# A change to a kernel

A Trainium2 kernel in raw Bass. Each change is traced through the code before it is run; then its result is given, and at the end why.

## The inputs

From the reference program:

~~~python
D_MODEL = 1024
BATCH = 1
SEQ = 1024
DEPTH = 1
DEC_BATCH = 8
DEC_SEQ = 1
PAST_LEN = 8192
PAGE_SIZE = 128
CONV_WIDTH = 3
CONV_A_WIDTH = D_MODEL // 2
SSM_WIDTH = D_MODEL // 2
SSM_GROUP = 16
SSM_GROUPS = SSM_WIDTH // SSM_GROUP
SSM_STATE = 64
D_FF = 2816
PLE_DIM = 256
NORM_EPS = 1e-6
DT_MIN = 1e-3
DT_MAX = 1e-1
IN_PROJ_WIDTH = 3 * CONV_A_WIDTH + SSM_WIDTH + 2 * D_MODEL
SPLITS = (CONV_A_WIDTH, 2 * CONV_A_WIDTH, 3 * CONV_A_WIDTH,
          3 * CONV_A_WIDTH + SSM_WIDTH, 3 * CONV_A_WIDTH + SSM_WIDTH + D_MODEL)
kernel_name = "hybrid_shortconv_s5_convffn_step"
~~~

The reference program's inputs, by name, type and shape:

~~~text
x_prompt: float32 [1, 1024, 1024]
x_sample: float32 [8, 1, 1024]
p_prompt: float32 [1, 1, 1024, 256]
p_sample: float32 [1, 8, 1, 256]
state_conv_a: float32 [1, 8, 2, 512]
state_ssm_re: float32 [1, 8, 32, 64]
state_ssm_im: float32 [1, 8, 32, 64]
state_ffn_conv: float32 [1, 8, 2, 2816]
norm_mix: float32 [1, 1024]
w_in: float32 [1, 1024, 4096]
conv_a_w: float32 [1, 3, 512]
conv_a_b: float32 [1, 512]
w_out_a: float32 [1, 512, 1024]
log_dt: float32 [1, 32]
lam_re: float32 [1, 32, 64]
lam_im: float32 [1, 32, 64]
b_re: float32 [1, 32, 64, 16]
b_im: float32 [1, 32, 64, 16]
c_re: float32 [1, 32, 16, 64]
c_im: float32 [1, 32, 16, 64]
d_skip: float32 [1, 512]
w_glu_a: float32 [1, 512, 1024]
w_glu_b: float32 [1, 512, 1024]
w_o: float32 [1, 1024, 1024]
norm_ffn: float32 [1, 1024]
w_up: float32 [1, 1024, 5632]
ffn_conv_w: float32 [1, 3, 2816]
ffn_conv_b: float32 [1, 2816]
w_down: float32 [1, 2816, 1024]
norm_ple: float32 [1, 1024]
w_ple_gate: float32 [1, 1024, 1024]
w_ple: float32 [1, 256, 1024]
norm_final: float32 [1024]
~~~

## The kernel

This version passes the check below. Parts that the changes do not touch are left out, as marked.

~~~python
import math
from contextlib import ExitStack
import concourse.bass as bass
from concourse import mybir
F32 = mybir.dt.float32
F32R = mybir.dt.float32r
I32 = mybir.dt.int32
ALU = mybir.AluOpType
ACT = mybir.ActivationFunctionType
P = 128
D = 1024
SEQ = 1024
NB = 8
T = SEQ + NB
NCH = 3
TN = T // NCH
DT = D // P
# ... lines 18 to 20 left out
FT = FF // P
FP = FT // 2
# ... lines 23 to 29 left out
HG = 16
NS = 64
CH = 8
NC = SEQ // CH
NBLK = NC // CH
# ... lines 35 to 47 left out
K_MIX, K_FFN, K_PLE, K_CAW, K_CAB, K_DSK, K_FW, K_FB = 0, 8, 16, 24, 36, 40, 44, 110
NK1, NK2 = 44, 88
# ... lines 50 to 54 left out
N_A0, G_A0 = 64, 56
N_P6, G_P6 = 65, 57
N_END, G_END = N_P6 + 12 * (FP - 1), G_P6 + 4 * (FP - 1)
N_DOWN_END = N_END + 3
N_P7, G_P7 = N_DOWN_END + DT, G_END + 3
N_PW0, N_G1 = N_P7 + 1, N_P7 + 2
N_P7L, G_P7L = N_P7 + 4, G_P7 + 2
N_P8 = N_P7L + 12
M_VEC = 0
# ... lines 64 to 85 left out
        self.eng, self.sem, self.n, self.i, self.per = eng, sem, 0, None, 0
# ... lines 87 to 96 left out
def decoder_step(nc, a, out):
    ctx = ExitStack()
    with ctx:
        def sem(name):
            return ctx.enter_context(nc.semaphore(name))
        base = (nc.sbuf_base + 31) // 32 * 32
        TB4 = 4 * T
        A0 = base
        B0 = A0 + 16 * TB4
        C0 = B0 + 8 * TB4
        D0 = C0 + 8 * TB4
        E0 = D0 + 8 * TB4
        def at(name, shape, off, dt=F32):
            return nc.alloc_sbuf_tensor_at(name, shape, dt, offset=off)
        XH = at("XH", [P, DT * T], A0, F32R)
        XL = at("XL", [P, DT * T], A0 + 8 * TB4, F32R)
        XLo = A0 + 8 * TB4
        VA1 = at("VEC1", [NK1, P], XLo + 4 * (7 * T + UCOL[2]))
        VA2 = at("VEC2", [NK2, P], XLo + 4 * (7 * T + UCOL[2]) + 512)
        CN = at("CN", [P, 2, 4, 2, NS], E0 + TB4 + 24576 + TB4)
        CBN = at("CBN", [2 * NB, CA + FF], B0 + 16384)
# ... lines 118 to 125 stand in the diff
        BB = at("BB", [P, 2, NJ, HG], B0 + 16384 + 9216)
        VA = at("VA", [P, 2 * CT * T], B0, F32R)
        TL = at("TL", [P, DT * T], B0, F32R)
        GH = at("GH", [P, 2 * T], B0, F32R)
        GL = at("GL", [P, 2 * T], B0 + 2 * TB4, F32R)
        PH = at("PH", [P, PT * T], B0 + 4 * TB4, F32R)
        PL = at("PL", [P, PT * T], B0 + 6 * TB4, F32R)
        SST = at("SST", [NB + 1, 2 * NJ * P], B0)
# ... lines 134 to 153 left out
        DST = at("DST", [P, 2, D], C0 + 16384)
        PST = at("PST", [P, DT, PLE], C0 + 24576)
        PHW = at("PHW", [P, 2 * D], C0 + 24576, F32R)
        PLW = at("PLW", [P, 2 * D], C0 + 16384, F32R)
        OST = at("OST", [NB + 2, CA + FF], C0)
        XT = at("XT", [P, DT * T], D0)
# ... lines 160 to 169 left out
        RS = at("RS", [P, T], E0)
        W0 = E0 + TB4
        WST = at("WST", [P, 2, D], W0)
        WH = at("WH", [P, 2 * D], W0 + 8192, F32R)
        WL = at("WL", [P, 2 * D], W0 + 16384, F32R)
# ... lines 175 to 185 left out
        IDN = at("IDN", [P, P], k0)
        ONES = at("ONES", [P, P], k0 + 512)
        KV = at("KV", [P, NK1 + NK2], k0 + 1024)
# ... lines 189 to 194 left out
        SSQ = at("SSQ", [P, 2, 16], k0 + 5440 + 1024)
        YST = [at(f"YST{b}", [P, 2, UC], D0 + 30464 + 8 * UC * b) for b in range(2)]
        EP = at("EP", [P, 1], k0 + 6464 + 128)
        SSC = at("SSC", [P, 4], k0 + 6592 + 32)
        PS = ctx.enter_context(nc.psum_tensor("PS", [P, 8, 512], F32))
        xscr = nc.dram_tensor("xscr", [DT, P, T], F32, kind="Internal").ap()
        uscr = nc.dram_tensor("uscr", [CA, T], F32, kind="Internal").ap()
# ... lines 202 to 217 left out
        s_po = sem("s_po")
        s_ev = sem("s_ev")
        s_sq = sem("s_sq")
        s_acc = sem("s_acc")
        s_xt = sem("s_xt")
        s_xe = [sem("s_xe0"), sem("s_xe1")]
        s_xh1 = sem("s_xh1")
        s_xl1 = sem("s_xl1")
        s_xq = sem("s_xq")
        s_xs = sem("s_xs")
        s_rs = sem("s_rs")
        s_xh = sem("s_xh")
# ... lines 230 to 235 stand in the diff
        s_xr = [sem("s_xr0"), sem("s_xr1")]
        s_ang = sem("s_ang")
        s_sin = sem("s_sin")
        s_pow = sem("s_pow")
# ... lines 240 to 276 left out
        s_dh = sem("s_dh")
        s_dl = sem("s_dl")
# ... lines 279 to 282 left out
        s_gf = sem("s_gf")
# ... lines 284 to 299 left out
        s_so = sem("s_so")
        s_out = sem("s_out")
        block = ctx.enter_context(nc.Block())
        def set3(n):
            s = n % 2
# ... lines 305 to 310 stand in the diff
        def halves(t):
            return OUTT[t % NOUT][0:P if t < DT else NB, :].rearrange("p (a b) -> p a b", a=2)
        def token_sums(t):
            return PS[0:P if t < DT else NB, sums_bank(t // 3), 400 + t:401 + t]
# ... lines 315 to 317 left out
        LAST_COLS = [slice(UCOL[c], UCOL[c + 1]) for c in range(NCH)]
# ... lines 319 to 342 left out
        def _(sp):
# ... lines 344 to 352 left out
            def load(slot, src, tiles=DT, off=0):
                dst = WST[:, slot, off * P:(off + tiles) * P].rearrange("p (k n) -> p k n", n=P)
                sp.dma_start(dst, src).then_inc(s_stage[slot], 16)
# ... lines 356 to 386 left out
            for r in range(2):
                sp.wait_ge(s_xe[r], DT + 1)
# ... lines 389 to 393 left out
            def load_u(q, U):
                src = uscr[q * P:(q + 1) * P, :].rearrange("(g h) t -> h g t", h=HG)
                for r in range(CH):
                    i = CH - 1 - r
                    sp.dma_start(U[r * HG:(r + 1) * HG, :, NB:NB + NC], src[:, :, i * NC:(i + 1) * NC]).then_inc(s_ul[q], 16)
                sp.dma_start(U[0:HG, :, 0:NB], src[:, :, SEQ:T]).then_inc(s_ul[q], 16)
                sp.dma_start(U[P - HG:P, :, NB + NC:UW], src[:, :, SEQ:T]).then_inc(s_ul[q], 16)
# ... lines 401 to 460 left out
            def y_loads(i):
# ... lines 462 to 467 left out
                for g in range(8):
                    sp.dma_start(TA[g * HG:(g + 1) * HG, 0:SEQ].rearrange("h (i c) -> h i c", c=NC),
                                 yscr[i * 8 + g].rearrange("(i h) c -> h i c", h=HG)[:, :, 0:NC]).then_inc(s_yl, 16)
                    sp.dma_start(TA[g * HG:(g + 1) * HG, SEQ:T], yscr[i * 8 + g, 0:HG, NC:UC]).then_inc(s_yl, 16)
# ... lines 472 to 497 left out
            sp.wait_ge(s_po, N_P5 + DT)
            sp.dma_start(PST[:, :, :], a["p_prompt"][0, 0].rearrange("(t p) d -> p t d", p=P)).then_inc(s_p, 16)
            sp.dma_start(PSS[:, :], a["p_sample"][0, :, 0, :]).then_inc(s_p, 16)
            sp.dma_start(DST[:, :, :], wdn[:, 0:2, :]).then_inc(s_dst, 16)
            with sp.Fori(0, FP - 1) as p:
                for j, col in ((1, p * 2 + 1), (2, p * 2 + (FT + 1)), (3, p * 2 + 2), (4, p * 2 + (FT + 2))):
                    sp.wait_ge(s_wl, p * 4 + (G_P6 + j - 1))
                    load((G_P6 + j) % 2, tiles_of(wup, col))
                    if j == 3:
                        sp.wait_ge(s_dl, p + 1)
                        sp.dma_start(DST[:, :, :], wdn[:, bass.ds(p * 2 + 2, 2), :]).then_inc(s_dst, 16)
# ... lines 509 to 511 left out
            for m in range(2):
                sp.wait_ge(s_wl, G_P7 + m - 1)
                load((G_P7 + m) % 2, tiles_of(wgt, m))
                if m == 0:
                    sp.wait_ge(s_dl, FP)
                    sp.dma_start(DST[:, :, :], wpl).then_inc(s_dst, 16)
            def gate_load_p7(m):
# ... lines 519 to 524 stand in the diff
            sp.dma_start(out["conv_a_s"][0, :, 0, :], a["state_conv_a"][0, :, 1, :]).then_inc(s_so, 16)
            sp.dma_start(out["ffn_p"][0, 0], OST[0:2, CA:]).then_inc(s_so, 16)
            sp.dma_start(out["ffn_s"][0, :, 1, :], OST[2:2 + NB, CA:]).then_inc(s_so, 16)
            sp.dma_start(out["ffn_s"][0, :, 0, :], a["state_ffn_conv"][0, :, 1, :]).then_inc(s_so, 16)
            for c, part in enumerate(("re", "im")):
# ... lines 530 to 539 stand in the diff
                if t < DT:
                    sp.dma_start(out["y_prompt"][0, t * P:(t + 1) * P, :], OUTT[t % NOUT][:, :]).then_inc(s_or[t % NOUT], 16)
                else:
# ... lines 543 to 548 stand in the diff
            nc.gpsimd.memset(ONES[:, :], 1.0).then_inc(s_idn, 1)
            nc.gpsimd.memset(EP[:, :], EPS).then_inc(s_idn, 1)
            nc.gpsimd.memset(SSQ[:, :, :], 1.0).then_inc(s_idn, 1)
            pool.wait_ge(s_idn, 4)
            nc.gpsimd.affine_select(out=IDN[:, :], in_=IDN[:, :], compare_op=ALU.not_equal, fill=1.0, base=0,
                                    pattern=[[-1, P]], channel_multiplier=1).then_inc(s_idn, 1)
            def lo(g, slot, tiles=DT):
                pool.wait_ge(s_wh, g + 1)
                w = slice(slot * D, slot * D + tiles * P)
                nc.gpsimd.tensor_tensor(WL[:, w], WST[:, slot, 0:tiles * P], WH[:, w].bitcast(F32),
                                        ALU.subtract).then_inc(s_wl, 1)
            def add_squares(m, sq):
                pool.wait_ge(s_sq, m + 1)
                pool.wait_ge(s_acc, m + 1)
                nc.gpsimd.tensor_tensor(RS[:, :], RS[:, :], sq[:, :], ALU.add).then_inc(s_acc, 1)
# ... lines 564 to 591 left out
            nc.gpsimd.memset(RS[:, :], 0.0).then_inc(s_acc, 1)
# ... lines 593 to 596 left out
            def lo_down(p):
                pool.wait_ge(s_dh, p + 1)
                nc.gpsimd.tensor_tensor(DLW[:, :], DST[:, :, :].rearrange("p f n -> p (f n)"),
                                        DHW[:, :].bitcast(F32), ALU.subtract).then_inc(s_dl, 1)
# ... lines 601 to 611 left out
            for m in range(1, DT):
                pool.wait_ge(s_sq, DT + m)
                pool.wait_ge(s_acc, DT + m + 1)
                nc.gpsimd.tensor_tensor(RS[:, :], RS[:, :], SQ[m % 3][:, :], ALU.add).then_inc(s_acc, 1)
# ... lines 616 to 624 left out
        def _(act):
            own = _Steps(act, s_ac)
            copy = lambda o, i, f=ACT.Copy, **k: nc.scalar.activation(o, i, f, **k)
            def hi(g, slot, n_first, tiles=DT, i=None, per_trip=0):
                act.wait_ge(s_stage[slot], _stage_count(g, i, per_trip))
                if n_first is not None:
                    act.wait_ge(s_po, n_first)
                copy(WH[:, slot * D:slot * D + tiles * P], WST[:, slot, 0:tiles * P]).then_inc(s_wh, 1)
            def evict_misc(k, o, i, **kw):
                act.wait_ge(s_md, k + 1)
                copy(o, i, **kw).then_inc(s_mf, 1)
            def split_hi(count, xt, m, gain, sq, sums):
                if not isinstance(sums, int):
                    act.wait_ge(s_acc, sums)
                copy(tile(XH, m), xt, scale=gain).then_inc(s_xh, 1)
                if isinstance(sums, int):
                    act.wait_ge(s_acc, sums)
                copy(sq[:, :], xt, ACT.Square).then_inc(s_sq, 1)
            def rms(count, n):
                act.wait_ge(s_nm, count)
                copy(v3(RS[:, :]), set3(n + 1), ACT.Sqrt, bias=EP[:, :], scale=1.0 / D).then_inc(s_rt, 1)
            for k in range(len(XSTEPS) - 1):
                t0, t1 = XSTEPS[k:k + 2]
                src = a["x_prompt"][0, t0 * P:t1 * P, :].rearrange("(t p) d -> p t d", p=P)
                act.dma_start(XN[:, t0:t1, :], src).then_inc(s_x[k], 16)
            act.dma_start(XS[:, :], a["x_sample"][:, 0, :]).then_inc(s_x[-1], 16)
            X3 = XT[:, :].rearrange("p (m t) -> p m t", t=T)
# ... lines 652 to 658 stand in the diff
                for m in range(DT):
                    copy(tile(XH, m)[:, UCOL[c]:UCOL[c + 1]], tile(XT, m)[:, UCOL[c]:UCOL[c + 1]],
                         scale=KV[:, K_MIX + m:K_MIX + m + 1]).then_inc(s_xh1, 1)
            def squares(first, end):
                for t in range(first, end):
                    act.wait_ge(s_xt, 2 * t + 2)
                    rows, ssq = (XN[:, t, :], SSQ[:, 0, t:t + 1]) if t < DT else (XS[:, :], SSQ[0:NB, 0, t:t + 1])
                    copy(rows, rows, ACT.Square, accum_out=ssq).then_inc(s_xq, 1)
            def store_u(q):
                act.wait_ge(s_ev, N_U + q + 1)
                ut = (TA, TBf)[q % 2][:, 0:SEQ].rearrange("p (i c) -> p i c", i=CH)
                act.dma_start(uscr[q * P:(q + 1) * P, 0:SEQ].rearrange("p (i c) -> p i c", i=CH), ut).then_inc(s_us[q], 16)
                act.dma_start(uscr[q * P:(q + 1) * P, SEQ:T], US[:, q, :]).then_inc(s_us[q], 16)
            act.wait_ge(s_idn, 5)
            copy(SSC[:, 2:3], EP[:, :])
            x_evict(0)
# ... lines 675 to 681 stand in the diff
            squares(0, 2)
            for t in range(3, 6):
                x_evict(t)
            split_x(1)
# ... lines 686 to 691 left out
            copy(SSQ[:, 1, 0:DT + 1], SSQ[:, 0, 0:DT + 1], ACT.Sqrt, bias=EP[:, :], scale=1.0 / D).then_inc(s_xs, 1)
# ... lines 693 to 704 left out
            def raw_h(q):
                act.wait_ge(s_po, N_P2 + 3 * q + 1)
# ... lines 707 to 711 left out
            def tap(q):
# ... lines 713 to 717 left out
                copy(TA[:, :], TBf[:, :], ACT.Identity, scale=KV[:, K_CAW + 2 * CT + q:K_CAW + 2 * CT + q + 1],
                     bias=KV[:, K_CAB + q:K_CAB + q + 1]).then_inc(s_cb, 1)
# ... lines 720 to 785 left out
            def tiles_p3(i):
# ... lines 787 to 807 left out
                copy(TC[:, SEQ:T], TA[:, SEQ:T], ACT.Gelu_apprx_tanh).then_inc(s_yg, 1)
# ... lines 809 to 816 left out
            with act.Fori(0, 4) as i:
                for j in range(2):
# ... lines 819 to 823 left out
                    act.wait_ge(s_po, i * 6 + (n + 2))
# ... lines 825 to 836 left out
            def hi_down(p, n_before):
                act.wait_ge(s_dst, p * 16 + 16)
                act.wait_ge(s_po, n_before)
                copy(DHW[:, :], DST[:, :, :].rearrange("p f n -> p (f n)")).then_inc(s_dh, 1)
            def conv_tap(f):
                act.wait_ge(s_fi, f + 1)
                copy(TBf[:, :], TA[:, :], ACT.Identity, scale=KV[:, bass.ds(f + (K_FW + 2 * FT), 1)],
                     bias=KV[:, bass.ds(f + K_FB, 1)]).then_inc(s_fb, 1)
# ... lines 845 to 866 left out
            def p_hi(k):
                act.wait_ge(s_md, M_PT + k + 1)
                if k < 4:
                    kk, h = divmod(k, 2)
                    copy(PH[:, kk * T + 512 * h:kk * T + 512 * (h + 1)], bank(M_PT + k)[:, :]).then_inc(s_ph, 1)
                else:
                    copy(PH[:, :].rearrange("p (k t) -> p k t", t=T)[:, :, SEQ:T],
                         bank(M_PT + k)[:, 0:2 * NB].rearrange("p (k t) -> p k t", t=NB)).then_inc(s_ph, 1)
# ... lines 875 to 885 left out
            act.wait_ge(s_dst, FP * 16 + 16)
            copy(PHW[:, :], DST[:, :, :].rearrange("p f n -> p (f n)")).then_inc(s_dh, 1)
# ... lines 888 to 891 left out
            for m in range(DT):
                act.wait_ge(s_ev, N_DOWN_END + m + 1)
                copy(tile(XH, m), tile(XT, m), scale=KV[:, K_PLE + m:K_PLE + m + 1]).then_inc(s_xh, 1)
                if m >= 4:
                    act.wait_ge(s_acc, DT + m - 1)
                if m == 0:
                    copy(RS[:, :], tile(XT, m), ACT.Square).then_inc(s_acc, 1)
                else:
                    copy(SQ[m % 3][:, :], tile(XT, m), ACT.Square).then_inc(s_sq, 1)
            def states_out(k):
                if k < 7:
                    w = 512 if k < 6 else 256
                    evict_misc(M_OUT + k, OST[:, 512 * k:512 * k + w], bank(M_OUT + k)[0:NB + 2, 0:w])
                else:
                    evict_misc(M_OUT + k, SST[:, 512 * (k - 7):512 * (k - 6)], bank(M_OUT + k)[0:NB + 1, :])
# ... lines 907 to 921 stand in the diff
                copy(tile(XT, m), tile(XT, m), scale=GFC[:, m:m + 1]).then_inc(s_xg, 1)
            def last_gate(c):
                u = LAST_COLS[c]
                act.wait_ge(s_ta, c + 1)
                copy(TA[:, u], TA[:, u], ACT.Sigmoid).then_inc(s_tsg, 1)
            def last_squares(c):
# ... lines 928 to 931 left out
                copy(x7, x7, scale=GFC[:, DT - 1:DT]).then_inc(s_g8, 1)
            def token_roots(g):
                act.wait_ge(s_sm, g + 1)
                for t in range(3 * g, 3 * g + 3):
                    if t in (3 * g, DT):
                        k = min(3, DT - t) if t < DT else 1
                        w = P if t < DT else NB
                        last = copy(RT[0:w, 0, t:t + k], PS[0:w, sums_bank(g), 400 + t:400 + t + k], ACT.Sqrt,
                                    bias=EP[0:w, :], scale=1.0 / D)
                last.then_inc(s_ss, 1)
            def out_act(t):
                act.wait_ge(s_tt, t + 1)
                act.wait_ge(s_ri, t // 3 + 1)
                if t >= NOUT:
# ... lines 946 to 957 stand in the diff
            last_squares(0)
            last_gate(1)
            token_roots(0)
            last_squares(1)
            copy(RT[:, 0, 9:10], EP[:, :], ACT.Sigmoid)
            last_gate(2)
            copy(RT[:, 0, 10:11], EP[:, :], ACT.Sqrt)
# ... lines 965 to 972 left out
        def _(dve):
# ... lines 974 to 977 left out
            def exp_small(o, x, e1, e2, ei):
                link(ts_(x, x, -87.0, 88.0, ALU.max, ALU.min))
                link(ts_(e1, x, 1.0 / math.log(2.0), MAGIC, ALU.mult, ALU.add))
                link(ts_(e1, e1, MAGIC, None, ALU.subtract))
# ... lines 982 to 987 left out
                link(nc.vector.tensor_copy(ei, e1))
                link(stt(o, e2, 1.0, ei.bitcast(F32), ALU.add, ALU.mult))
            X3 = XT[:, :].rearrange("p (m t) -> p m t", t=T)
            def x_evict(t):
# ... lines 992 to 998 stand in the diff
                for m in range(DT):
                    u = slice(UCOL[c], UCOL[c + 1])
                    dve.wait_ge(s_xh1, DT * c + m + 1)
                    stt(tile(XL, m)[:, u], tile(XT, m)[:, u], KV[:, K_MIX + m:K_MIX + m + 1], tile(XH, m)[:, u].bitcast(F32),
                        ALU.mult, ALU.subtract).then_inc(s_xl1, 1)
            def ct_evict(c):
                dve.wait_ge(s_md, M_CT + c + 1)
                both = bank(M_CT + c)[:, :].rearrange("p (j two h) -> p two j h", two=2, h=HG)
                for two in range(2):
                    rows = slice(two * NS, two * NS + NS)
                    last = ts_(CTT[rows, c, :, :], both[rows, two], (1.0, -1.0)[c], None, ALU.mult)
                last.then_inc(s_mf, 1)
            def inverse_roots():
                dve.wait_ge(s_xs, 1)
                r = SSQ[:, 1, 0:DT + 1]
                nc.vector.reciprocal(r, r).then_inc(s_rs, 1)
# ... lines 1015 to 1033 left out
            dtb = DTM[:, :].unsqueeze(2).to_broadcast([NJ, 2, NS])
            lre, lim = LAM[:, 0, :], LAM[:, 1, :]
            half = "j (two p) -> j two p"
            two = lambda v: v.rearrange(half, two=2)
            link(tt(two(E3[:, :]), two(lim), dtb, ALU.mult))
            link(ts_(KF[:, 0, :], E3[:, :], 1.0 / (2 * math.pi), 0.25, ALU.mult, ALU.add))
# ... lines 1040 to 1045 stand in the diff
                    link(stt(dst, KF[:, c, :], -part, src, ALU.mult, ALU.add))
                    src = dst
            link(ts_(KF[:, 0, :], CS[:, 0, :], math.pi / 2, None, ALU.add))
# ... lines 1049 to 1055 stand in the diff
                dve.wait_ge(s_xh, count + 1)
                stt(tile(XL, m), xt, gain, tile(XH, m).bitcast(F32), ALU.mult, ALU.subtract).then_inc(s_xl, 1)
            def evict_u(q):
                n = N_U + q
                dve.wait_ge(s_po, n + 1)
# ... lines 1061 to 1064 left out
                tt(US[:, q, :], PS[:, 3 * (n % 2) + 2, SEQ - UCOL[2]:T - UCOL[2]], RS[:, SEQ:T], ALU.mult)
                o = (TA, TBf)[q % 2][:, 0:SEQ].rearrange("p (i k b) -> p i k b", i=CH, k=CH)
                last = None
                for c in range(NCH):
                    u0, u1 = UCOL[c], min(UCOL[c + 1], SEQ)
# ... lines 1070 to 1095 left out
            def cmul(dst, src, by, n):
# ... lines 1097 to 1099 left out
                tt(q1, rows(src, 0), b[0], ALU.mult).then_inc(s_dv, 1)
                link2(tt(q2, rows(src, 1), b[1], ALU.mult))
                link(tt(rows(dst, 0), q1, q2, ALU.subtract))
                tt(q1, rows(src, 0), b[1], ALU.mult).then_inc(s_dv, 1)
# ... lines 1104 to 1113 left out
            def recip(count):
                dve.wait_ge(s_rt, count)
                link(nc.vector.reciprocal(RS[:, :], RS[:, :]))
            def scaled(n, o, wait_n=None):
                dve.wait_ge(s_po, (n if wait_n is None else wait_n) + 1)
                tt(v3(o), set3(n), v3(RS[:, :]), ALU.mult).then_inc(s_ev, 1)
# ... lines 1120 to 1177 left out
            def scan_spread(q):
# ... lines 1179 to 1185 left out
                src = [blk[:, c, js, CH - 1, 0:NBLK - 1].unsqueeze(2).to_broadcast(shp) for c in range(2)]
# ... lines 1187 to 1208 left out
            def conv_c(q):
                n = N_P2 + 3 * q + 1
                dve.wait_ge(s_po, n + 1)
# ... lines 1212 to 1217 left out
            def conv_b(q):
# ... lines 1219 to 1221 left out
                dve.wait_ge(s_po, n + 1)
                tt(v3(TA[:, :]), set3(n), v3(TA[:, :]), ALU.mult).then_inc(s_ev, 1)
            def va_lo(q):
                dve.wait_ge(s_vh, q + 1)
                tt(tile(VA, VA_HI[q] + 1), TA[:, :], tile(VA, VA_HI[q]).bitcast(F32), ALU.subtract).then_inc(s_vl, 1)
# ... lines 1227 to 1258 left out
            nc.vector.tensor_copy(SSC[:, 0:1], EP[:, :]).then_inc(s_yl2, 1)
            with dve.Fori(0, 4) as i:
                own.enter(i, 2)
                for j in range(2):
# ... lines 1263 to 1272 left out
                    dve.wait_ge(s_po, i * 4 + (n + 2))
                    tt(v3(tf), set3(n + 1), v3(tf), ALU.mult).then_inc(s_ev, 1)
                dve.wait_ge(s_yg, i * 3 + 3)
                tt(tile(YGL, i), TC[:, :], tile(YGH, i).bitcast(F32), ALU.subtract).then_inc(s_yl2, 1)
                own.leave(4)
            dve.wait_ge(s_yl2, CT + 1)
            nc.vector.tensor_copy(SSC[:, 0:1], EP[:, :]).then_inc(s_tf, 1)
            nc.vector.tensor_copy(SSC[:, 1:2], EP[:, :]).then_inc(s_tl, 1)
            with dve.Fori(0, 4) as i:
                own.enter(i, 2)
                for j in range(2):
# ... lines 1284 to 1288 left out
                    dve.wait_ge(s_po, i * 6 + (n + 3))
# ... lines 1290 to 1295 left out
                    tt(tile(TL, m), TA[:, :], tile(TH, m).bitcast(F32), ALU.subtract).then_inc(s_tl, 1)
                own.leave(4)
            with dve.Fori(0, 4) as i:
                for j in range(2):
# ... lines 1300 to 1302 left out
                    dve.wait_ge(s_po, i * 2 + (n + 1))
# ... lines 1304 to 1306 left out
            def up_a(f, n, wait_n):
                dve.wait_ge(s_po, wait_n + 1)
                if not isinstance(f, int) or f:
                    dve.wait_ge(s_fc, f)
                tt(v3(TA[:, :]), set3(n), v3(RS[:, :]), ALU.mult).then_inc(s_ev, 1)
                dve.wait_ge(s_ev, wait_n + 1)
                nc.vector.tensor_copy(LAST[:, bass.ds(f + CT, 1), :].rearrange("p t n -> p (t n)"),
                                      TA[:, SEQ - 2:T]).then_inc(s_fi, 1)
# ... lines 1315 to 1317 left out
            def up_b(f, j, n, wait_n):
# ... lines 1319 to 1324 left out
                tt(tile(GL, j), TC[:, :], tile(GH, j).bitcast(F32), ALU.subtract).then_inc(s_gl, 1)
            def down(n, wait_n, ms):
                for m in ms:
                    dve.wait_ge(s_po, wait_n + (m + 1))
                    xm = v3(tile(XT, m))
                    tt(xm, set3(n + m), xm, ALU.add).then_inc(s_ev, 1)
            dve.wait_ge(s_acc, DT + 1)
            nc.vector.tensor_copy(SSC[:, 2:3], EP[:, :]).then_inc(s_gl, 1)
# ... lines 1333 to 1346 left out
            def p_lo(k):
                dve.wait_ge(s_ph, k + 1)
                if k < 4:
                    kk, h = divmod(k, 2)
                    w = slice(kk * T + 512 * h, kk * T + 512 * (h + 1))
                    tt(PL[:, w], bank(M_PT + k)[:, :], PH[:, w].bitcast(F32), ALU.subtract).then_inc(s_mf, 1)
                else:
                    w3 = lambda t: t.rearrange("p (k t) -> p k t", t=T)[:, :, SEQ:T]
                    tt(w3(PL[:, :]), bank(M_PT + k)[:, 0:2 * NB].rearrange("p (k t) -> p k t", t=NB),
                       w3(PH[:, :].bitcast(F32)), ALU.subtract).then_inc(s_mf, 1)
# ... lines 1357 to 1365 left out
            for c in range(NCH):
                u = slice(c * TN, (c + 1) * TN)
# ... lines 1368 to 1370 left out
                else:
                    dve.wait_ge(s_po, n + 1)
                tb = tt(TC[:, u], PS[:, 3 * (n % 2) + c, 0:TN], RS[:, u], ALU.mult)
                if c < NCH - 1:
                    link(tb)
                else:
                    tb.then_inc(s_ev, 1)
                    dve.wait_ge(s_ev, n + 1)
                dve.wait_ge(s_ge, FT)
# ... lines 1380 to 1394 stand in the diff
                dve.wait_ge(s_sp, m + 1)
                dve.wait_ge(s_po, wp + 1)
                if not isinstance(m, int) or m:
                    dve.wait_ge(s_xo, m)
# ... lines 1399 to 1401 left out
            ple(0, N_P7, N_PW0, N_P7, N_PW0)
            ple(1, N_G1, N_G1 + 1, N_G1, N_G1 + 1)
# ... lines 1404 to 1410 left out
            def last_scaled(c):
                u = LAST_COLS[c]
                dve.wait_ge(s_tg, c + 1)
                tt(TA[:, u], PS[:, 3 * (n % 2) + c, 0:u.stop - u.start], RS[:, u], ALU.mult).then_inc(s_ta, 1)
# ... lines 1415 to 1421 left out
            def inverse_token_roots(g):
                dve.wait_ge(s_ss, g + 1)
                if g < 2:
                    nc.vector.reciprocal(RT[:, 1, 3 * g:3 * g + 3], RT[:, 0, 3 * g:3 * g + 3]).then_inc(s_ri, 1)
                else:
                    nc.vector.reciprocal(RT[0:NB, 1, DT:DT + 1], RT[0:NB, 0, DT:DT + 1])
                    nc.vector.reciprocal(RT[:, 1, 6:DT], RT[:, 0, 6:DT]).then_inc(s_ri, 1)
            def out_dve(t):
# ... lines 1430 to 1434 left out
                ts_(halves(t), out_banks(t), RT[0:w, 1, t:t + 1], None, ALU.mult).then_inc(s_oe[0], 1)
# ... lines 1436 to 1449 left out
        def _(pe):
            mm, tr = nc.tensor.matmul, nc.tensor.transpose
            def product(n, wait_n, slot_off, ks, xh, xl, ready=None, wh=WH, wl=WL):
                if not isinstance(wait_n, int) or wait_n >= 2:
                    pe.wait_ge(s_ev, wait_n - 1)
                last = None
                for k in range(ks):
                    if ready is not None:
                        ready(k)
                    w = slice(slot_off + k * P, slot_off + (k + 1) * P)
                    for r, (ww, xx) in enumerate(((wh, xh), (wh, xl), (wl, xh))):
                        for c in range(NCH):
                            cols = slice(k * T + c * TN, k * T + (c + 1) * TN)
                            last = mm(PS[:, 3 * (n % 2) + c, 0:TN], ww[:, w], xx[:, cols],
                                      start=(k == 0 and r == 0), stop=(k == ks - 1 and r == 2))
                last.then_inc(s_po, 1)
            def group(g):
                pe.wait_ge(s_wl, g + 1)
            def misc(k):
                if k >= 2:
                    pe.wait_ge(s_mf, k - 1)
                return bank(k)
            def sum_squares(n, tiles):
                if n:
                    pe.wait_ge(s_ev, n)
                pe.wait_ge(s_acc, tiles)
                last = None
                for c in range(NCH):
                    last = mm(PS[:, 3 * ((n + 1) % 2) + c, 0:TN], ONES[:, :], RS[:, c * TN:(c + 1) * TN], start=True, stop=True)
# ... lines 1479 to 1495 stand in the diff
                if c == 0:
                    group(n)
                for k in range(DT):
                    if first:
                        pe.wait_ge(s_xl1, DT * c + k + 1)
                    ws = slice(n * D + k * P, n * D + (k + 1) * P)
                    for r, (ww, xx) in enumerate(((WH, XH), (WH, XL), (WL, XH))):
                        last = mm(PS[:, 3 * n + c, 0:w], ww[:, ws], xx[:, k * T + UCOL[c]:k * T + UCOL[c + 1]],
                                  start=(k == 0 and r == 0), stop=(k == DT - 1 and r == 2))
                if c == NCH - 1:
                    last.then_inc(s_po, 1)
            def u_product(q, between=None):
# ... lines 1508 to 1519 left out
                last.then_inc(s_po, 1)
            def rs_turns():
                pe.wait_ge(s_rs, 1)
                for b in range(2):
                    dst = misc(M_RS[b])
                    for t in range(4 * b, 4 * b + 4):
                        last = tr(dst[:, (t - 4 * b) * P:(t - 4 * b + 1) * P], SSQ[:, 1, t:t + 1].to_broadcast([P, P]), IDN[:, :])
                    if b == 1:
                        last = tr(PS[:, 2, 512 - NB:512], SSQ[0:NB, 1, DT:DT + 1].to_broadcast([NB, P]), IDN[0:NB, 0:NB])
                    last.then_inc(s_md, 1)
            pe.wait_ge(s_idn, 5)
# ... lines 1531 to 1537 stand in the diff
            for t in range(3, 6):
                x_turn(t)
            u_chunk(1, 0, False)
            u_chunk(0, 1, True)
            for t in range(6, 9):
                x_turn(t)
            pe.wait_ge(s_cn, 64)
            for r in range(2):
                pe.wait_ge(s_xe[r], DT + 1)
            for c in range(2):
                b = misc(M_CT + c)
                for e in range(4):
                    last = tr(b[:, e * P:(e + 1) * P], CN[:, c, e, :, :].rearrange("p two n -> p (two n)"), IDN[:, :])
# ... lines 1551 to 1646 left out
            def out_a(n, wait_n, g):
# ... lines 1648 to 1657 left out
                last.then_inc(s_po, 1)
            def gate(n, wait_n, g):
                group(g)
                product(n, wait_n, 0, DT, XH, XL)
# ... lines 1662 to 1675 left out
            def glu(n, wait_n, g):
                group(g)
                product(n + 1, wait_n + 1, D, CT, YGH, YGL, lambda k: pe.wait_ge(s_yl2, k + 2))
                product(n + 2, wait_n + 2, D + CT * P, CT, YGH, YGL)
# ... lines 1680 to 1688 left out
            with pe.Fori(0, 4) as i:
                for j in range(2):
                    group(i * 2 + (G_P5 + j))
                    product(N_P5 + j, i * 2 + (N_P5 + j), j * D, DT, TH, TL, lambda k: pe.wait_ge(s_tl, k + 2))
            group(G_A0)
            def product_lo_last(n, slot_off, count, tiles):
                pe.wait_ge(s_ev, n - 1)
                for lo in range(2):
# ... lines 1697 to 1703 stand in the diff
                                last = mm(PS[:, 3 * (n % 2) + c, 0:TN], ww[:, w], xx[:, k * T + c * TN:k * T + (c + 1) * TN],
                                          start=(k == 0 and lo == 0 and ww is WH), stop=(k == DT - 1 and lo == 1))
                last.then_inc(s_po, 1)
            product_lo_last(N_A0, 0, 0, DT + 1)
            rms_read(1)
            def down(n, wait_n, p):
                pe.wait_ge(s_dl, p + 1)
# ... lines 1711 to 1716 left out
            def down_out(n, wait_n, m, xh, xl, wh=DHW, wl=DLW, ready=None):
# ... lines 1718 to 1727 left out
                last.then_inc(s_po, 1)
            def product_columns(n, slot_off):
                pe.wait_ge(s_ev, n - 1)
                for c in range(NCH):
# ... lines 1732 to 1736 left out
                    last.then_inc(s_pc if c < NCH - 1 else s_po, 1)
            def down_columns(n):
                pe.wait_ge(s_gl, FT)
                for k in range(2):
                    for m in range(2):
# ... lines 1742 to 1750 left out
                        if k == 1:
                            last.then_inc(s_po, 1)
# ... lines 1753 to 1770 left out
            for j in range(3):
# ... lines 1772 to 1774 left out
                else:
                    product_columns(N_END + j, ((G_END + j) % 2) * D)
                for k in ((2, 3), (4,), ())[j]:
                    transpose_p(k)
            down(N_DOWN_END, N_DOWN_END, FP - 1)
            group(G_P7)
            product_lo_last(N_P7, 0, DT, 2 * DT + 1)
            def states_out(k):
                b = misc(M_OUT + k)
                if k < 7:
                    for t in range(4 * k, min(4 * k + 4, CT + FT)):
                        last = tr(b[0:NB + 2, (t - 4 * k) * P:(t - 4 * k + 1) * P], LAST[:, t, :], IDN[:, :])
                else:
                    for r in range(4):
# ... lines 1789 to 1808 stand in the diff
                w, u = UCOL[c + 1] - UCOL[c], UCOL[c]
                if c == 0:
                    pe.wait_ge(s_ev, n - 1)
                for k in range(DT):
                    ws = slice(D + k * P, D + (k + 1) * P)
                    for r, (ww, xx) in enumerate(((WH, XH), (WH, XL), (WL, XH))):
                        last = mm(PS[:, 3 * (n % 2) + c, 0:w], ww[:, ws], xx[:, k * T + u:k * T + u + w],
# ... lines 1816 to 1827 left out
            def square_sums(g):
                pe.wait_ge(s_qa, DT - 2)
                pe.wait_ge(s_q8, g + 1)
                for t in range(3 * g, 3 * g + 3):
                    cols = slice(t * P, min(t * P + P, T))
# ... lines 1833 to 1891 left out
~~~

## The check

Each version is built for the chip and then run in the instruction-level simulator with its race detector on. The run must end, and the outputs must be finite and agree with the reference within bounds. A version can fail by a data race, a semaphore race, a deadlock, NaN or inf, wrong values, a read of memory that it has not written, or a refusal by the build. The simulator fills memory that was never written with NaN and refuses most reads of bytes that still belong to an earlier tile. The race detector takes semaphore waits and drains, with what follows from them, as order. Queue order serves between TensorE's matmuls and transposes, except in the row-tile case below; on another engine it does not order a compute instruction's write after an earlier compute instruction's read, whatever the distance. It also counts as data races, when nothing orders them, two engines on one PSUM bank and 32-partition quadrant, reads included; two matmuls from different row tiles of one tiling mode into one bank and quadrant; and two Pool instructions in which different Q7 cores both read or both write the same 16 partitions, the cores being counted from each operand's start partition. A wait on an engine's compute instruction covers its earlier compute instructions. Most reads of SBUF or PSUM bytes last written under another tensor's name are refused, padding included.

## Change 1, to the kernel above

~~~diff
--- before.py
+++ after.py
@@ -118,8 +118,8 @@
         S0N = at("S0N", [NB, 2, NJ * P], B0)
         OUTT = [at(f"OUTT{i}", [P, D], (C0 + 4096 * i) if i < 4 else (B0 + 4096 * (i - 2))) for i in range(NOUT)]
         SQA = at("SQA", [P, T], B0)
-        GFC = at("GFC", [P, DT], B0 + TB4)
-        RT = at("RT", [P, 2, 12], B0 + TB4 + 32)
+        GFC = at("GFC", [P, DT], E0 + 4 * TB4 + 26144)
+        RT = at("RT", [P, 2, 12], E0 + 4 * TB4 + 26176)
         XN = at("XN", [P, DT, D], B0)
         W1T = at("W1T", [P, 2, NJ, CH * HG], B0)
         MT = at("MT", [P, NJ * (CH + 1) * HG], B0 + 16384)
@@ -230,6 +230,8 @@
         s_xl = sem("s_xl")
         s_nm = sem("s_nm")
         s_rt = sem("s_rt")
+        s_r7 = sem("s_r7")
+        s_t7 = sem("s_t7")
         s_dv = sem("s_dv")
         s_ac = sem("s_ac")
         s_xsp = sem("s_xsp")
@@ -305,6 +307,8 @@
             return PS[:, 3 * s:3 * s + 3, 0:TN]
         def bank(k):
             return PS[:, 6 + k % 2, :]
+        def xbank(t, half):
+            return PS[:, ((6, 7), (2, 5))[t % 2][half], :]
         def out_banks(t):
             b = (6, 0, 3)[t % 3]
             return PS[0:P if t < DT else NB, b:b + 2, :]
@@ -519,6 +523,10 @@
                 sp.wait_ge(s_wl, G_P7 + m - 1)
                 load(m % 2, tiles_of(wgt, m))
             gate_load_p7(2)
+            sp.wait_ge(s_po, N_P7 + 1)
+            sp.dma_start(GFC[:, :], a["norm_final"].rearrange("(t p) -> p t", p=P),
+                         allow_slow_non_contiguous=True).then_inc(s_gf, 16)
+            gate_load_p7(3)
             sp.wait_ge(s_mf, M_OUT + 15)
             sp.dma_start(out["conv_a_p"][0, 0], OST[0:2, 0:CA]).then_inc(s_so, 16)
             sp.dma_start(out["conv_a_s"][0, :, 1, :], OST[2:2 + NB, 0:CA]).then_inc(s_so, 16)
@@ -530,10 +538,7 @@
                 half = SST[:, c * NJ * P:(c + 1) * NJ * P]
                 sp.dma_start(out[f"ssm_{part}_p"][0].rearrange("b g p -> b (g p)"), half[0:1, :]).then_inc(s_so, 16)
                 sp.dma_start(out[f"ssm_{part}_s"][0].rearrange("b g p -> b (g p)"), half[1:1 + NB, :]).then_inc(s_so, 16)
-            sp.wait_ge(s_so, 160)
-            sp.dma_start(GFC[:, :], a["norm_final"].rearrange("(t p) -> p t", p=P),
-                         allow_slow_non_contiguous=True).then_inc(s_gf, 16)
-            for m in range(3, DT):
+            for m in range(4, DT):
                 gate_load_p7(m)
             for t in range(DT + 1):
                 sp.wait_ge(s_oe[t % 2], t // 2 + 1)
@@ -543,6 +548,7 @@
                     sp.dma_start(out["y_sample"][:, 0, :], OUTT[t % NOUT][0:NB, :]).then_inc(s_or[t % NOUT], 16)
             for r in range(NOUT):
                 sp.wait_ge(s_or[r], 16 * len(range(r, DT + 1, NOUT)))
+            sp.wait_ge(s_so, 160)
         @block.gpsimd
         def _(pool):
             nc.gpsimd.memset(IDN[:, :], 0.0).then_inc(s_idn, 1)
@@ -652,7 +658,7 @@
             def x_evict(t):
                 w = P if t < DT else NB
                 act.wait_ge(s_xt, 2 * t + 1)
-                copy(X3[:, 0:4, t * P:t * P + w], bank(0)[:, :].rearrange("p (m t) -> p m t", t=P)[:, :, 0:w]).then_inc(s_xe[0], 1)
+                copy(X3[:, 0:4, t * P:t * P + w], xbank(t, 0)[:, :].rearrange("p (m t) -> p m t", t=P)[:, :, 0:w]).then_inc(s_xe[0], 1)
             def split_x(c):
                 for r in range(2):
                     act.wait_ge(s_xe[r], 3 * (c + 1))
@@ -675,7 +681,7 @@
             x_evict(1)
             hi(0, 0, None)
             x_evict(2)
-            evict_misc(M_VEC, KV[:, :], PS[:, 5, 0:NK1 + NK2])
+            evict_misc(M_VEC, KV[:, :], PS[:, 4, 0:NK1 + NK2])
             act.wait_ge(s_mf, M_VEC + 1)
             split_x(0)
             hi(1, 1, None)
@@ -907,15 +913,19 @@
             def ple_gate(m, n):
                 act.wait_ge(s_ev, n + 1)
                 copy(TA[:, :], TA[:, :], ACT.Sigmoid).then_inc(s_sp, 1)
-            rms(2, N_P7)
+            act.wait_ge(s_nm, 2)
+            sums = PS[:, 3 * ((N_P7 + 1) % 2), :]
+            copy(SSQ[:, 0, 0:DT], sums[:, 0:DT], ACT.Sqrt, bias=EP[:, :], scale=1.0 / D)
+            copy(SSQ[0:NB, 0, DT:DT + 1], sums[0:NB, DT:DT + 1], ACT.Sqrt, bias=EP[0:NB, :], scale=1.0 / D).then_inc(s_rt, 1)
+            states_out(0)
             hi(G_P7L, 0, N_PW0)
-            for k in range(15):
+            for k in range(1, 4):
                 states_out(k)
             def squares_and_gain(m):
                 act.wait_ge(s_xo, m + 1)
                 if m == 0:
-                    act.wait_ge(s_po, N_P7)
                     act.wait_ge(s_gf, 16)
+                    act.wait_ge(s_so, 160)
                 if m > 1:
                     act.wait_ge(s_qa, m - 1)
                 copy((TC if m else SQA)[:, :], tile(XT, m), ACT.Square).then_inc(s_q7, 1)
@@ -946,12 +956,17 @@
                     act.wait_ge(s_or[t % NOUT], 16 * (t // NOUT))
                 copy(halves(t), out_banks(t), scale=RT[:, 1, t:t + 1]).then_inc(s_oe[1], 1)
             ple_gate(0, N_P7)
+            for k in range(4, 12):
+                states_out(k)
             ple_gate(1, N_G1)
-            squares_and_gain(0)
             for m in range(2, DT - 1):
                 n = N_P7L + 2 * (m - 2)
                 hi(G_P7 + m + 1, (m + 1) % 2, n)
+                for k in range(12, 15 if m == 2 else 12):
+                    states_out(k)
                 ple_gate(m, n)
+                if m == 2:
+                    squares_and_gain(0)
                 squares_and_gain(m - 1)
             squares_and_gain(DT - 2)
             last_gate(0)
@@ -992,7 +1007,7 @@
                 w = P if t < DT else NB
                 dve.wait_ge(s_xt, 2 * t + 2)
                 nc.vector.tensor_copy(X3[:, 4:8, t * P:t * P + w],
-                                      bank(1)[:, :].rearrange("p (m t) -> p m t", t=P)[:, :, 0:w]).then_inc(s_xe[1], 1)
+                                      xbank(t, 1)[:, :].rearrange("p (m t) -> p m t", t=P)[:, :, 0:w]).then_inc(s_xe[1], 1)
             def split_x(c):
                 for r in range(2):
                     dve.wait_ge(s_xe[r], 3 * (c + 1))
@@ -1040,6 +1055,8 @@
             link(ts_(KF[:, 1, :], E3[:, :], 1.0 / (2 * math.pi), None, ALU.mult))
             link(ts_(KF[:, :, :], KF[:, :, :], MAGIC, MAGIC, ALU.add, ALU.subtract))
             for c in range(2):
+                if c == 1:
+                    inverse_roots()
                 dst = CS[:, c, :]
                 src = E3[:, :]
                 for part in (6.28125, 1.93500518798828125e-3, 3.0199159819e-7):
@@ -1049,7 +1066,6 @@
             link(nc.vector.tensor_copy(KF[:, 1, :], CS[:, 1, :]))
             ts_(KF[:, :, :], KF[:, :, :], -3.1415925, 3.1415925, ALU.max, ALU.min).then_inc(s_ang, 1)
             link(tt(two(E3[:, :]), two(lre), dtb, ALU.mult))
-            inverse_roots()
             rs_evict(0)
             rs_evict(1)
             def split_lo(count, xt, m, gain):
@@ -1380,15 +1396,24 @@
                 tt(TC[:, u], TC[:, u], TBf[:, u], ALU.mult).then_inc(s_g, 1)
                 dve.wait_ge(s_gh, FT + c)
                 tt(tile(GL, 1)[:, u], TC[:, u], tile(GH, 1)[:, u].bitcast(F32), ALU.subtract).then_inc(s_gl, 1)
-            dve.wait_ge(s_dh, FP + 1)
-            tt(PLW[:, 0:D], DST[:, 0, :], PHW[:, 0:D].bitcast(F32), ALU.subtract)
-            tt(PLW[:, D:], DST[:, 1, :], PHW[:, D:].bitcast(F32), ALU.subtract).then_inc(s_dl, 1)
             for m in range(DT + 3):
                 if m < DT:
                     down(N_DOWN_END, N_DOWN_END, (m,))
+                if m == 1:
+                    dve.wait_ge(s_dh, FP + 1)
+                    tt(PLW[:, 0:D], DST[:, 0, :], PHW[:, 0:D].bitcast(F32), ALU.subtract)
+                if m == 2:
+                    tt(PLW[:, D:], DST[:, 1, :], PHW[:, D:].bitcast(F32), ALU.subtract).then_inc(s_dl, 1)
                 if m >= 3:
                     split_lo(DT + m - 3, tile(XT, m - 3), m - 3, KV[:, K_PLE + m - 3:K_PLE + m - 2])
-            recip(2)
+            dve.wait_ge(s_rt, 2)
+            nc.vector.reciprocal(SSQ[0:NB, 1, DT:DT + 1], SSQ[0:NB, 0, DT:DT + 1])
+            nc.vector.reciprocal(SSQ[:, 1, 0:DT], SSQ[:, 0, 0:DT]).then_inc(s_r7, 1)
+            dve.wait_ge(s_t7, 1)
+            roots = PS[:, 3 * ((N_P7 + 1) % 2):3 * ((N_P7 + 1) % 2) + 3, :]
+            nc.vector.tensor_copy(RS[:, 0:SEQ].rearrange("p (a b) -> p a b", a=2), roots[:, 0:2, :])
+            nc.vector.tensor_copy(RS[:, SEQ:T], roots[:, 2, 0:NB]).then_inc(s_t7, 1)
+            dve.wait_ge(s_t7, 2)
             def ple(m, n_g, n_p, wg, wp):
                 dve.wait_ge(s_po, wg + 1)
                 tt(v3(TA[:, :]), set3(n_g), v3(RS[:, :]), ALU.mult).then_inc(s_ev, 1)
@@ -1479,17 +1504,31 @@
                 last.then_inc(s_nm, 1)
             def rms_read(count):
                 pe.wait_ge(s_rt, count)
+            def token_squares(n, tiles):
+                pe.wait_ge(s_ev, n)
+                pe.wait_ge(s_acc, tiles)
+                for t in range(DT + 1):
+                    cols = slice(t * P, min(t * P + P, T))
+                    last = mm(PS[0:P if t < DT else NB, 3 * ((n + 1) % 2), t:t + 1], RS[:, cols], ONES[:, 0:1], start=True, stop=True)
+                last.then_inc(s_nm, 1)
+            def root_turns(n):
+                pe.wait_ge(s_r7, 1)
+                for t in range(DT):
+                    tr(PS[:, 3 * ((n + 1) % 2) + t // 4, (t % 4) * P:(t % 4 + 1) * P],
+                       SSQ[:, 1, t:t + 1].to_broadcast([P, P]), IDN[:, :])
+                tr(PS[:, 3 * ((n + 1) % 2) + 2, 0:NB], SSQ[0:NB, 1, DT:DT + 1].to_broadcast([NB, P]),
+                   IDN[0:NB, 0:NB]).then_inc(s_t7, 1)
             def x_turn(t):
                 w = P if t < DT else NB
                 if t in XSTEPS:
                     pe.wait_ge(s_x[XSTEPS.index(t)], 16)
                 for half in range(2):
-                    if t:
-                        pe.wait_ge(s_xe[half], t)
+                    if t >= 2:
+                        pe.wait_ge(s_xe[half], t - 1)
                     for m in range(4):
                         f = slice((4 * half + m) * P, (4 * half + m + 1) * P)
                         src = XN[:, t, f] if t < DT else XS[:, f]
-                        last = tr(bank(half)[:, m * P:m * P + w], src, IDN[0:w, 0:w])
+                        last = tr(xbank(t, half)[:, m * P:m * P + w], src, IDN[0:w, 0:w])
                     last.then_inc(s_xt, 1)
             def u_chunk(n, c, first):
                 w = UCOL[c + 1] - UCOL[c]
@@ -1531,7 +1570,7 @@
             for t in range(3):
                 x_turn(t)
             pe.wait_ge(s_vec, 16 * 8)
-            b = PS[:, 5, :]
+            b = PS[:, 4, :]
             tr(b[:, 0:NK1], VA1[:, :], IDN[0:NK1, 0:NK1])
             tr(b[:, NK1:NK1 + NK2], VA2[:, :], IDN[0:NK2, 0:NK2]).then_inc(s_md, 1)
             u_chunk(0, 0, True)
@@ -1697,7 +1736,7 @@
                     for k in range(DT):
                         pe.wait_ge(s_xl if lo else s_xh, count + k + 1)
                         if lo and k == DT // 2:
-                            sum_squares(n, tiles)
+                            (sum_squares if n == N_A0 else token_squares)(n, tiles)
                         w = slice(slot_off + k * P, slot_off + (k + 1) * P)
                         for ww, xx in (((WH, XL),) if lo else ((WH, XH), (WL, XH))):
                             for c in range(NCH):
@@ -1789,20 +1828,22 @@
                         c, j = divmod(4 * (k - 7) + r, NJ)
                         last = tr(b[0:NB + 1, r * P:(r + 1) * P], FS[:, c, j, :], IDN[:, :])
                 last.then_inc(s_md, 1)
-            for k in range(8):
-                states_out(k)
-            rms_read(2)
+            states_out(0)
+            root_turns(N_P7)
+            states_out(1)
+            states_out(2)
+            states_out(3)
+            pe.wait_ge(s_t7, 2)
             pe.wait_ge(s_dl, FP + 1)
             down_out(N_PW0, N_PW0, 0, PH, PL, PHW, PLW)
-            for k in range(8, 15):
-                states_out(k)
             group(G_P7 + 1)
-            product(N_G1, N_G1, D, DT, XH, XL)
+            product(N_G1, N_G1, D, DT, XH, XL, lambda k: states_out(4 + k))
             down_out(N_G1 + 1, N_G1 + 1, 1, PH, PL, PHW, PLW)
             for m in range(2, DT - 1):
                 n = N_P7L + 2 * (m - 2)
                 group(G_P7 + m)
-                product(n, n, (m % 2) * D, DT, XH, XL)
+                product(n, n, (m % 2) * D, DT, XH, XL,
+                        (lambda k: states_out(12 + k) if k < 3 else None) if m == 2 else None)
                 down_out(n + 1, n + 1, m, PH, PL, PHW, PLW)
             n = N_P7L + 10
             def last_gate(c):
~~~

### Trace

1. The diff, in order.
- GFC (32 B) and RT (96 B) move from B0+TB4 to E0+4·TB4+26144.
- New semaphores s_r7 and s_t7.
- `xbank`: even t uses banks 6/7, odd t uses banks 2/5.
- SP: the GFC load and gate load 3 come before the state stores; the `s_so` 160 wait moves to the end.
- ACT: x_evict source, VEC from bank 4, token-wise Sqrt into SSQ, states_out split 0 / 1-3 / 4-11 / 12-14, squares_and_gain(0) after gate 2.
- DVE: x_evict source, earlier inverse_roots, PLW inside the down loop, reciprocals on SSQ, copy into RS.
- PE: token_squares, root_turns, looser x_turn waits, VEC to bank 4, states_out inside products.

2. Does x_turn overwrite an unread bank? For t=0 (6/7) and t=1 (2/5) there is no wait and the banks are distinct. t=2 waits `s_xe[half] >= 1`, so eviction 0 is done. t=3 waits for 2, covering eviction 1 of banks 2/5. t=8 waits for 7, covering t=6. ACT still waits `2*t+1` and DVE `2*t+2`, against two PE increments per t. The waits permit each reuse exactly.

3. Do the other early matmuls meet banks 2, 4 or 5? u_chunk(0,0) is bank 0, (1,0) bank 3, (0,1) bank 1. Bank 4 holds VEC, and x_turn no longer touches bank 5 while VEC is there. Chunk (0,2) would use bank 2, (1,1) bank 4, (1,2) bank 5; none is issued before `pe.wait_ge(s_xe[r], DT + 1)` in the printed order. ACT passes its VEC copy and `s_mf` wait before x_evict(3), so s_xe[0]=9 also covers the VEC read. Closed.

4. Can the earlier inverse_roots hang? It waits `s_xs >= 1`, from ACT's Sqrt, which precedes line 693. The DVE work moved behind it is only the c=1 angle chain up to `s_ang` and one E3 product. ACT lines 686-691 are left out; the printed calls before them wait on x evictions, which no moved DVE line supplies. SSQ is disjoint by name from KF, CS and E3, and inverse_roots makes no own-step increment.

5. Who owns the new GFC/RT bytes? W0+24576 is E0+TB4+24576, and three T-wide tiles would end at E0+4·TB4+24576. If k0 is that, KV ends at k0+1552 and GFC starts at k0+1568, RT at k0+1600, ending at k0+1696. SSQ at k0+6464 lies above. Lines 175-185 and 189-194 are left out, so the neighbour is not shown. Under their own names, GFC is written by the DMA after s_po 197 and read after `s_gf` 16; RT columns are written by ACT or DVE before reads. Nothing printed overlaps.

6. SP flow. N_P7=196, G_P7=100. gate_load_p7(3) waits s_wl 102, meaning group 101's low part is done, so WST slot 1 is free. Neither wait depends on the state stores. The ten stores still bring s_so to 160.

7. Does anything overwrite OST or SST during their DMAs? SQA at B0 overlaps SST, but ACT waits `s_so` 160 before writing SQA. OUTT is written after token_roots on ACT, later in ACT order; DVE reaches it through s_ss, so the same wait covers it. Removing the `s_po` N_P7 wait is harmless: ple_gate(2) comes first and depends on later products.

8. PLW. DST and PLW share C0+16384. At m=1 DVE waits s_dh 12, so ACT has read DST into PHW; each half is subtracted onto its own bytes. s_dl reaches 12 at m=2, and PE waits for it only before the PW0 product. ACT's PHW copy precedes its XH loop. Lines 888-891 are left out. No printed cycle arises.

9. token_squares, n=196: bank 3, columns 0..8, after s_ev 196 and s_acc 17. Column t of partition p gets the sum over RS[:, 128t+p]; t=8 writes 8 partitions. Each start clears the bank's flags, not data, as the Trainium skill's PSUM page says, and no column accumulates. The surrounding product is in banks 0-2. ACT reads [128,8] and [8,1], exactly what was written.

10. Chain: s_nm 2, ACT Sqrt, s_rt 2, DVE reciprocals (the last one carries s_r7), then PE root_turns in banks 3, 4 and 5. ACT has finished bank 3 by then. Transposes of the broadcast give RS[i,128t+p] = root of token 128t+p: four in bank 3, four in bank 4, eight columns in bank 5. DVE copies 2×512 plus 8 columns, legal fp32 from PSUM to SBUF. The RS overwrite follows PE's RS read through the chain. The per-op DRAIN does not make a same-engine read after write safe, per the Trainium skill's VectorE page; ple's read of RS after these copies needs a wait or an explicit drain, and `dve.wait_ge(s_t7, 2)` supplies the wait.

11. Is s_t7 ambiguous? PE raises it to 1, DVE waits for that and then raises it to 2; PE waits for 2. The increments are ordered. N_PW0=197 overwrites banks 3-5 only after 2.

12. states_out trips. PE k waits `s_mf` M_OUT+k-1. k=0: as before. k=2 needs ACT's 0, issued before hi(102), whose s_po 197 is already produced. k=3 needs ACT's 1. Product 198 (banks 0-2) issues k=4..11; k=4 needs ACT's 2 and k=6 needs ACT's 4, which follows ple_gate(0). That gate needs s_ev 197 from DVE, which needs only s_po 197 and RS. Product 200 issues 12..14: ACT first takes ple_gate(1) (s_ev 199 after product 198), then hi(103) with s_po 200, given by PE 199 beforehand. ACT then evicts 12-14 before ple_gate(2). No circle.

13. Is the late SST write safe? SST spans B0..B0+16384; PH starts at B0+16512. GH/GL reads ended with PE's down before these transposes. OST is 13312 B, below PLW at C0+16384. Later use of banks 6/7 for outputs follows gate 2 and later gates, which ACT issues after copy 14.

14. Does delaying squares_and_gain(0) stall Pool? sq0 and sq1 still precede gate 3 and hi(104). The Pool adds are left out; an add combining SQA and TC needs sq1, whose place relative to gate 3 is unchanged.

15. Forecast: no fault found. The riskiest new access is the RS rewrite from banks 3-5, closed by `dve.wait_ge(s_t7, 1)` and the s_nm/s_rt/s_r7 chain; the remaining doubt is the unseen neighbour of GFC/RT. A pass is expected.

Verdict before the run: it passes the check (chance of passing: 85 in 100).

### Result

The version passed the check. It also gave the right result on a Trainium2 chip.

## Why change 1 passed

A near version deadlocked:

~~~text
DeadlockException: Deadlock detected!
simulate(): machine quiescent with 46 timeline(s) still parked — deadlock:
  core 0 I-1698: parked on SemWait { wait: SyncWait { sync_type: semaphore, id: 203, ant_name: Some("s_gf"), wait_mode: sem_ge_imm, wait_value: Some(16), wait_reg: None }, receive_overhead_ns: 8 }
  core 0 I-2928: parked on SemWait { wait: SyncWait { sync_type: semaphore, id: 121, ant_name: Some("s_po"), wait_mode: sem_ge_reg, wait_value: None, wait_reg: Some("DVE_tmp_2925") }, receive_overhead_ns: 7 }
[cut]
~~~

From that version to this one (the hunks that bear on the fault; 10 others are left out):

~~~diff
--- before.py
+++ after.py
@@ -119,6 +119,6 @@
         OUTT = [at(f"OUTT{i}", [P, D], (C0 + 4096 * i) if i < 4 else (B0 + 4096 * (i - 2))) for i in range(NOUT)]
         SQA = at("SQA", [P, T], B0)
-        GFC = at("GFC", [P, DT], B0 + TB4)
-        RT = at("RT", [P, 2, 12], B0 + TB4 + 32)
+        GFC = at("GFC", [P, DT], E0 + 4 * TB4 + 26144)
+        RT = at("RT", [P, 2, 12], E0 + 4 * TB4 + 26176)
         XN = at("XN", [P, DT, D], B0)
         W1T = at("W1T", [P, 2, NJ, CH * HG], B0)
@@ -522,4 +524,8 @@
                 load(m % 2, tiles_of(wgt, m))
             gate_load_p7(2)
+            sp.wait_ge(s_po, N_P7 + 1)
+            sp.dma_start(GFC[:, :], a["norm_final"].rearrange("(t p) -> p t", p=P),
+                         allow_slow_non_contiguous=True).then_inc(s_gf, 16)
+            gate_load_p7(3)
             sp.wait_ge(s_mf, M_OUT + 15)
             sp.dma_start(out["conv_a_p"][0, 0], OST[0:2, 0:CA]).then_inc(s_so, 16)
@@ -533,8 +539,5 @@
                 sp.dma_start(out[f"ssm_{part}_p"][0].rearrange("b g p -> b (g p)"), half[0:1, :]).then_inc(s_so, 16)
                 sp.dma_start(out[f"ssm_{part}_s"][0].rearrange("b g p -> b (g p)"), half[1:1 + NB, :]).then_inc(s_so, 16)
-            sp.wait_ge(s_so, 160)
-            sp.dma_start(GFC[:, :], a["norm_final"].rearrange("(t p) -> p t", p=P),
-                         allow_slow_non_contiguous=True).then_inc(s_gf, 16)
-            for m in range(3, DT):
+            for m in range(4, DT):
                 gate_load_p7(m)
             for t in range(DT + 1):
@@ -921,6 +925,6 @@
                 act.wait_ge(s_xo, m + 1)
                 if m == 0:
-                    act.wait_ge(s_po, N_P7)
                     act.wait_ge(s_gf, 16)
+                    act.wait_ge(s_so, 160)
                 if m > 1:
                     act.wait_ge(s_qa, m - 1)
@@ -956,5 +960,4 @@
                 states_out(k)
             ple_gate(1, N_G1)
-            squares_and_gain(0)
             for m in range(2, DT - 1):
                 n = N_P7L + 2 * (m - 2)
@@ -963,4 +966,6 @@
                     states_out(k)
                 ple_gate(m, n)
+                if m == 2:
+                    squares_and_gain(0)
                 squares_and_gain(m - 1)
             squares_and_gain(DT - 2)
~~~

The easiest place to break is the loop between ACT and SP around the fifteen state evictions. SP starts the state stores only after `sp.wait_ge(s_mf, M_OUT + 15)`, and ACT's `states_out(12)` to `states_out(14)` stand in the m=2 trip, behind `hi(G_P7 + m + 1, ...)`.

In the near version GFC was loaded after `sp.wait_ge(s_so, 160)`, so behind that s_mf wait, while ACT called `squares_and_gain(0)`, with its `act.wait_ge(s_gf, 16)`, before the m=2 trip. ACT waited for GFC, SP for evictions that ACT had not reached. The message's "s_gf" wait for 16 names that arm; its s_po wait on a DVE register is likely a follower, since the rest is cut.

Here the GFC load waits only for `s_po` 197 and stands before the stores. Its new address, outside SST's 16,384 bytes at B0, permits that; at B0 + 4128 it lay inside them. `gate_load_p7(3)` also moves ahead, because hi(103) precedes evictions 12 to 14. `squares_and_gain(0)` follows `ple_gate(2, ...)`, so its `act.wait_ge(s_so, 160)`, which protects SST from the SQA write, is met by evictions already issued.

These rules come from the code: each queue stops at an unmet wait.

The trace in hindsight. The forecast was right. Steps 6, 7 and 12 decide it together: GFC and gate load 3 do not depend on the stores, SQA is guarded by s_so 160, and evictions 12 to 14 come before that wait. Step 12 names s_po 200 for hi(103) but not its staged load, which step 6 supplies.

Step 3 is false in "x_turn no longer touches bank 5 while VEC is there": VEC now sits in bank 4, and x_turn has newly begun to use bank 5, at odd t; before it used only 6 and 7. Its conclusion on VEC stands.

Steps 4, 5, 8 and 14 rested partly on left-out lines. The pass settles, for the simulator and the chip run, the doubt about the neighbour of GFC and RT.

To carry over. When evictions are moved later on one queue, check every load that another queue issues behind a wait for all of them, and confirm that the evicting queue needs none of those loads before its last eviction. If a load is moved ahead of stores to break such a loop, check that its buffer no longer overlaps the bytes being stored.
